# A change to a kernel

A Trainium2 kernel in raw Bass. Each change is traced through the code before it is run; then its result is given, and at the end why.

## The inputs

From the reference program:

~~~python
D_MODEL = 1024
BATCH = 1
SEQ = 256
DEPTH = 1
N_HEADS = 8
HEAD_DIM = 64
ATTN_WIDTH = N_HEADS * HEAD_DIM
ROPE_THETA = 10000.0
MOBA_BLOCK = 256
MOBA_TOPK = 3
Q_CHUNK = 64
SSM_GROUP_SIZE = 16
SSM_GROUPS = 32
SSM_WIDTH = SSM_GROUPS * SSM_GROUP_SIZE
SSM_STATE = 64
DT_MIN = 0.001
DT_MAX = 0.1
IN_WIDTH = SSM_WIDTH + 3 * ATTN_WIDTH + 2 * D_MODEL
N_EXPERTS = 32
TOP_K = 4
D_FF = D_MODEL
SWIGLU_ALPHA = 1.702
SWIGLU_LIMIT = 7.0
MOE_BLOCK = 128
NORM_EPS = 1e-6
NEG_INF = -1e30
DEPTH_2 = 2
N_MIXERS = 2
EPS = 1e-6
NEG_INF_2 = -1e30
MIX_WIDTH = D_MODEL
TOK_WIDTH = 3 * MIX_WIDTH // 4
MEM_WIDTH = MIX_WIDTH // 4
DILATED_GROUPS = ((128, 1), (512, 4), (2048, 16))
ATT_HEAD_DIM = 64
ATT_HEADS = TOK_WIDTH // ATT_HEAD_DIM
HEADS_PER_GROUP = ATT_HEADS // len(DILATED_GROUPS)
BAND_BLOCK = 64
REL_BUCKETS = 32
REL_MAX_DIST = 1024
DN_HEAD_DIM = 128
DN_HEADS = TOK_WIDTH // DN_HEAD_DIM
DN_CONV = 5
DN_CHUNK = 64
MEM_LEN = 256
MEM_HEADS = 4
_drawn_inputs = setup_inputs
def setup_inputs(seed=0):
    out = dict(first_inputs(seed))
    for name, value in second_inputs(seed + 1).items():
        if name != "x":
            out[name + "_2"] = value
    return out
def setup_inputs(seed=0):
    import zlib
    import numpy as np
    out = dict(_drawn_inputs(seed))
    spreads = {}
    factors = {'ssm_lam_re': 64.0,
     'b_gate': 8.0,
     'b_up': 8.0,
     'b_down': 8.0,
     'ssm_b_re': 2.752,
     'ssm_c_re': 5.182,
     'ssm_c_im': 3.054}
    for name, (base, spread) in spreads.items():
        noise = np.random.default_rng([zlib.crc32(name.encode()), seed]).standard_normal(out[name].shape)
        drawn = base * np.exp(spread * noise) if base else spread * noise
        out[name] = jnp.asarray(drawn.astype(out[name].dtype))
    for name, factor in factors.items():
        out[name] = (out[name] * factor).astype(out[name].dtype)
    return out
~~~

## The kernel

This version passes the check below. Parts that the changes do not touch are left out, as marked.

~~~python
from contextlib import ExitStack
import numpy as np
import concourse.bass as bass
from concourse import mybir
P = 128
D = 1024
SEQ = 256
TT = SEQ // P
KD = D // P
EPS = 1e-6
NEG = -1e30
HEADS, HD = 8, 64
# ... lines 13 to 17 left out
E, TOPK, CAP = 32, 4, 64
# ... lines 19 to 21 left out
TW, MW = 768, 256
GROUPS = ((128, 1), (512, 4), (2048, 16))
ATT_HEADS, HPG = 12, 4
BUCKETS, MAX_DIST = 32, 1024
# ... lines 26 to 32 left out
def shape_constants():
# ... lines 34 to 64 left out
    main = np.ascontiguousarray(np.concatenate(cols, 1))
# ... lines 66 to 88 left out
def block_kernel(nc, A, out, names):
# ... lines 90 to 92 left out
    def sem(name):
        return ctx.enter_context(nc.semaphore(name))
# ... lines 95 to 98 left out
    def cols_bc(ap, n):
        return bass.AP(ap.tensor, ap.offset, [list(d) for d in ap.ap] + [[0, n]])
    def rows_bc(ap, n):
        return bass.AP(ap.tensor, ap.offset, [list(ap.ap[0]), [0, n]] + [list(d) for d in ap.ap[1:]])
    class Ordered:
        def __init__(self, eng, own):
            self.eng, self.own, self.n, self.told, self.base = eng, own, 0, {}, None
        def __call__(self, ins, tells=None):
            if tells is None:
                self.n += 1
                ins.then_inc(self.own, 1)
                self.eng.wait_ge(self.own, self.n if self.base is None else self.base + self.n)
# ... lines 111 to 115 left out
    with ctx:
        CON = sb("constants", A["k_main"].shape[1])
        X = sb("x_res", TT * D)
# ... lines 119 to 121 left out
        x3 = X[:, :].rearrange("p (t d) -> p t d", t=TT)
# ... lines 123 to 126 left out
        def bank(b, n=1, rows=P):
            return PS[0:rows, b * 512:(b + n) * 512]
        def ar(at, n, rows=P):
            return AR[0:rows, at:at + n]
        def sm(at, n, rows=P):
            return SM[0:rows, at:at + n]
        ident = con("ident")
        slot_ready = [sem(f"slot_ready{i}") for i in range(SLOTS)]
        pieces = []
        filled = [0] * SLOTS
        def hold(used, count):
            pieces.append((None, used, count))
            return RING[:, (len(pieces) - 1) % SLOTS * SLOT_W:((len(pieces) - 1) % SLOTS + 1) * SLOT_W]
        def piece(src, used, count):
            pieces.append((src, used, count))
            n = len(pieces) - 1
            filled[n % SLOTS] += 1
            shape = [s for s in src.shape][1:]
            w = int(np.prod(shape))
            v = RING[:, (n % SLOTS) * SLOT_W:(n % SLOTS) * SLOT_W + w]
            if len(shape) > 1:
                v = v.rearrange("p (k n) -> p k n", k=shape[0])
            return n, v, filled[n % SLOTS]
        def arrived(pe, pc):
            n, place, loads = pc
            pe.wait_ge(slot_ready[n % SLOTS], 16 * loads)
            return place
        def by_k(w, c0, c1):
            return w[:, c0:c1].rearrange("(k p) n -> p k n", p=P)
        ada_w = A["ada_w"][0]
        w_in = A["w_in"][0]
        (act_order, dve_order) = (sem(n) for n in (
            "act_order", "dve_order"))
# ... lines 160 to 164 left out
        sq_done, ms_done, rt_done = sem("sq_done"), sem("ms_done"), sem("rt_done")
# ... lines 166 to 170 left out
            sem(n) for n in ("bu_ps", "bu_read", "st_ready", "y_ps", "y_ready", "gel_ready"))
# ... lines 172 to 177 stand in the diff
        pc_ada = [piece(by_k(ada_w, n * 512, n * 512 + 512), ada_ps, n + 1) for n in range(6)]
        pc_in = [piece(by_k(w_in, n * 512, n * 512 + 512), proj_ps, n + 1) for n in range(4)]
        pc_ada2 = [piece(by_k(ada_w, n * 512, n * 512 + 512), ada_ps, 6 + 1 + (n - 6) // 4) for n in range(6, 12)]
        pc_gate = [piece(by_k(w_in, (4 + n) * 512, (5 + n) * 512), gate_ps, TT * (n + 1)) for n in range(4)]
        HELD = hold(mod_ps, 2)
        pc_wa = piece(by_k(A["w_attn_branch"][0], 0, D), out_ps, 1)
# ... lines 184 to 189 stand in the diff
        condrep = ar3(3072, 1024, KD)
        gpre, gpost = ar(4096, D), ar(5120, D)
# ... lines 192 to 213 left out
        adaS = HELD[:, 2048:3072]
# ... lines 215 to 220 stand in the diff
        cosR, sinR = sm(320, SEQ), sm(576, SEQ)
# ... lines 222 to 224 left out
        def dma(eng, dst, src, s):
            eng.dma_start(dst, src, allow_slow_non_contiguous=True).then_inc(s, 16)
        def row(ap1):
            return bass.AP(ap1.tensor, ap1.offset, [[0, P]] + [list(d) for d in ap1.ap])
        def stream(sp, first, last):
            for n in range(first, last):
                if n >= SLOTS:
                    sp.wait_ge(pieces[n - SLOTS][1], pieces[n - SLOTS][2])
                src = pieces[n][0]
                if src is None:
                    continue
                shape = list(src.shape)[1:]
                v = RING[:, (n % SLOTS) * SLOT_W:(n % SLOTS) * SLOT_W + int(np.prod(shape))]
# ... lines 238 to 243 stand in the diff
            for g in range(2):
# ... lines 245 to 249 left out
            for n, a in enumerate(("ssm_c_re", "ssm_c_im")):
# ... lines 251 to 256 stand in the diff
            dma(pool, gpre, row(A["mix_pre_g"][0]), mod_in)
            dma(pool, gpost, row(A["mix_post_g"][0]), mod_in)
        def sp_first(sp):
# ... lines 260 to 262 left out
            sp.wait_ge(ssm_in, 16 * 5)
            sp.wait_ge(rope_in, 16)
            stream(sp, 2, FIRST)
        def act_s0(act, o):
# ... lines 267 to 276 left out
            o(act.activation(cosR, cosR, ACT.Sin))
# ... lines 278 to 283 stand in the diff
        def act_tables(act, o, h):
# ... lines 285 to 291 left out
        def quarter_on(dve, o, outp, x, tmp):
# ... lines 293 to 298 stand in the diff
            dve.wait_ge(rope_in, 16)
# ... lines 300 to 382 left out
                m.then_inc(ada_ps, 1)
# ... lines 384 to 389 stand in the diff
                    pe.wait_ge(bc_ev, n - 1)
# ... lines 391 to 395 left out
        def act_rms(act, o, srcs, junk, n):
            for t in range(TT):
                o(act.activation(junk, srcs[t], ACT.Square, accum_out=ssq[:, t:t + 1]), sq_done if t == TT - 1 else None)
            act.wait_ge(ms_done, n)
            o(act.activation(rms, rms, ACT.Sqrt), rt_done)
        def dve_rms(dve, o, n, width=D):
            dve.wait_ge(sq_done, n)
# ... lines 403 to 409 stand in the diff
        D_BASE = 4 * (TURNS.index("delta") + 1)
        def pe_turn(pe, src3, which):
            for t in range(TT):
                pe.wait_ge(nat_ready, TT * TURNS.index(which) + t + 1)
                for b in range(2):
                    for k in range(4):
                        kk = 4 * b + k
                        m = pe.transpose(bank(2 * t + b)[:, k * P:(k + 1) * P], src3[:, t, kk * P:(kk + 1) * P], ident)
                    m.then_inc(turn_ps, 1)
        def act_turned(act, o, dst3, which):
            for t in range(TT):
                for b in range(2):
                    act.wait_ge(turn_ps, turn_base(which) + 2 * t + b + 1)
                    o(act.copy(dst3[:, 4 * b:4 * b + 4, t * P:(t + 1) * P],
                               bank(2 * t + b).rearrange("p (k m) -> p k m", k=4)), turned)
        def pe_after_turn(pe, which):
            pe.wait_ge(turned, turn_base(which) + 4)
# ... lines 427 to 445 left out
        def pe_s2(pe):
# ... lines 447 to 457 left out
            for n in range(2):
                ws = [arrived(pe, pc) for pc in pc_ada2[4 * n:4 * n + 4]]
                for k in range(KD):
                    for j, w in enumerate(ws):
                        m = pe.matmul(bank(n)[32 * j:32 * j + 32, :], cond32[:, k, :], w[:, k, :], start=(k == 0), stop=(k == KD - 1),
                                      tile_position=(0, 32 * j))
                m.then_inc(ada_ps, 1)
        def act_s2(act, o):
# ... lines 466 to 476 left out
            o(act.copy(adaS[:, 0:512], bank(0)), rows_ready)
# ... lines 478 to 483 stand in the diff
                o(dve.tensor_tensor(rtmp, bank(4 + 2 * n, 2).rearrange("p (c s) -> p c s", c=4), rows_bc(sinR, 4), ALU.mult))
# ... lines 485 to 668 left out
        def pe_s5(pe):
# ... lines 670 to 673 left out
            def mod_rows(blocks):
                for n in blocks:
                    j = 32 * (n % 4)
                    one = CON[j:j + 1, names["ones"][0]:names["ones"][0] + P]
# ... lines 678 to 692 stand in the diff
            o(dve.scalar_tensor_tensor(Af, bank(2, 2), 1.0, Af, ALU.add, ALU.add), mod_read)
            o(dve.tensor_tensor(Af, Af, gpre2, ALU.mult))
# ... lines 695 to 708 stand in the diff
        assert SLOTS == 6
        rout_in = sem("rout_in")
        odd_ready = [sem(f"odd_gate_ready{h}") for h in range(2)]
        (mk_ready, pos_ready, wT_ready, bias_in) = (sem(n) for n in (
            "mk_ready", "pos_ready", "wT_ready", "bias_in"))
        ff_ps, x2_ready = sem("ff_ps"), sem("x2_ready")
        class Steps:
            def __init__(self, kind):
                self.p_ready = sem(kind + "_p_ready")
                self.pw_ready = sem(kind + "_pw_ready")
                self.x_ps = sem(kind + "_x_ps")
                self.x_ready = sem(kind + "_x_ready")
                self.pwT_ps = sem(kind + "_pwT_ps")
                self.pwT_ready = sem(kind + "_pwT_ready")
                self.g_ps = sem(kind + "_g_ps")
                self.u_ps = sem(kind + "_u_ps")
                self.gm_ready = sem(kind + "_gm_ready")
                self.sg_ready = sem(kind + "_sg_ready")
                self.a_ready = sem(kind + "_a_ready")
                self.aT_ps = sem(kind + "_aT_ps")
                self.aT_ready = sem(kind + "_aT_ready")
                self.d_ps = sem(kind + "_d_ps")
                self.y_out = sem(kind + "_y_out")
# ... lines 732 to 738 stand in the diff
        rw, rb = ar3(13312, 256, KD), ar(13568, E)
# ... lines 740 to 743 left out
        cnt = ar(14016, E).bitcast(i32)
# ... lines 745 to 751 stand in the diff
        def pool_s6(pool):
# ... lines 753 to 755 left out
            dma(pool, gpre2, row(A["ffn_pre_g"][0]), rout_in)
# ... lines 757 to 766 stand in the diff
            for t in range(TT):
                for k in range(KD):
# ... lines 769 to 774 stand in the diff
            pe.matmul(bank(7)[:, E:2 * E], con("ones"), mk[:, 0, :], start=False, stop=True)
            for t in range(TT):
                m = pe.matmul(bank(7)[:, 2 * E:3 * E], con("ones"), mk[:, t, :], start=(t == 0), stop=(t == 1))
            m.then_inc(router_ps, 1)
            for t in range(TT):
                m = pe.transpose(bank(0, 1, E)[:, t * P:(t + 1) * P], wt[:, t, 0:E], ident)
# ... lines 781 to 787 stand in the diff
                                  start=True, stop=False, skip_group_check=True)
# ... lines 789 to 806 stand in the diff
# ... lines 807 to 812 left out
                o(dve.tensor_scalar(mk[:, t, :], con("experts"), idxf[:, t, 0:1], None, ALU.is_equal))
                for k in range(1, TOPK):
                    o(dve.scalar_tensor_tensor(mk[:, t, :], con("experts"), idxf[:, t, k:k + 1], mk[:, t, :], ALU.is_equal, ALU.add))
# ... lines 816 to 819 left out
            for t in range(TT):
                o(dve.tensor_scalar(wt[:, t, 0:E], con("experts"), idxf[:, t, 0:1], ew[:, t, 0:1], ALU.is_equal, ALU.mult))
                for k in range(1, TOPK):
# ... lines 823 to 829 stand in the diff
# ... lines 830 to 838 left out
        def dve_choose(dve, s, e, r, odd):
# ... lines 840 to 842 left out
            dve.tensor_copy(Ee[odd], ident[0:E, bass.ds(e, 1)].to_broadcast([E, CAP])).then_inc(s.p_ready, 1)
# ... lines 844 to 849 left out
        def dve_glu(dve, s, n):
            dve.wait_ge(s.g_ps, n)
            dve.tensor_scalar(gm, bank(0), LIMIT, None, ALU.min).then_inc(s.gm_ready, 1)
            dve.wait_ge(s.u_ps, n)
# ... lines 854 to 859 left out
        def act_gathered(act, s, n, xT, before=None):
            for b in range(2):
                act.wait_ge(s.x_ps, n * 2 if before is None else before + 1 + b)
                act.copy(xT[:, 4 * b:4 * b + 4, :].rearrange("p k m -> p (k m)"), bank(2 + b)).then_inc(s.x_ready, 1)
        def act_weights(act, s, n, pwT):
            act.wait_ge(s.pwT_ps, n)
            act.copy(pwT, bank(3)[:, 0:SEQ]).then_inc(s.pwT_ready, 1)
# ... lines 867 to 869 left out
        def act_hidden(act, s, n):
            act.wait_ge(s.aT_ps, n)
            act.copy(actT, bank(2)).then_inc(s.aT_ready, 1)
        def act_out(act, s, n):
            act.wait_ge(s.d_ps, n)
            act.copy(Yb, bank(1)).then_inc(s.y_out, 1)
# ... lines 876 to 919 left out
        def pe_main(pe, e, odd, weights):
# ... lines 921 to 924 left out
            pe.wait_ge(main.x_ready, n * 2 + 1)
# ... lines 926 to 935 left out
        def dve_main(dve, e, odd):
            n = e + 1
            dve.wait_ge(main.pwT_ps, n)
            dve_choose(dve, main, e + 1, 0, 1 - odd)
            dve_glu(dve, main, n)
        def pe_further(pe, e, odd, n):
            pe.wait_ge(main.pwT_ready, e + 2)
# ... lines 943 to 955 left out
        def dve_further(dve, e, odd, r, n):
            dve.wait_ge(main.pwT_ps, e + 2)
# ... lines 958 to 969 left out
        def expert_rounds(eng, first_round, extra_round):
            eng.wait_ge(pos_ready, 1)
# ... lines 972 to 978 left out
        def pe_s7(pe):
            def first(i, e, odd):
                def weights(n):
                    for h in range(2):
                        if n == 0:
                            there, before = (odd_ready[h], 0) if odd else (slot_ready[E_SLOT[h]], E_USED[h])
                            pe.wait_ge(there, i * 16 + 16 * (before + 1))
# ... lines 986 to 991 stand in the diff
            pe.wait_ge(main.y_out, E)
# ... lines 993 to 999 left out
        def load_in(sp, name, e, odd=0):
            i = ("w_gate", "w_up", "w_down").index(name)
            w = A[name][0][e:e + 1] if isinstance(e, int) else A[name][0][bass.ds(e, 1)]
            for h in range(2):
                if i < 2:
                    src, dst = w[:, :, h * 512:(h + 1) * 512], (gate_w[odd], up_w)[i][h]
                else:
                    src, dst = w[:, h * 512:(h + 1) * 512, :], down_w[h]
                there = odd_ready[h] if i == 0 and odd else slot_ready[E_SLOT[2 * i + h]]
# ... lines 1009 to 1020 stand in the diff
            def behind(e, i, odd):
                further(sp, e, taken)
                sp.wait_ge(main.u_ps, e + 1)
                sp.wait_ge(extra.s_ps, taken)
                load_in(sp, "w_up", e + 1)
                sp.wait_ge(main.d_ps, e + 1)
# ... lines 1027 to 1033 left out
        def post(dve, o, n, b0, gain, tells, tmp):
            dve_rms(dve, o, n)
            for t in range(TT):
                o(dve.scalar_tensor_tensor(tmp, bank(b0 + 2 * t, 2), rms[:, t:t + 1], gain, ALU.mult, ALU.mult))
# ... lines 1038 to 1071 stand in the diff
                w = A["att_w_out_2"][0]
# ... lines 1073 to 1084 left out
        gA, gB = ar(2048, D), ar(3072, D)
# ... lines 1086 to 1099 stand in the diff
        tmpP = ar(4096, D)
        tmpJ = ar(5120, D)
        PRE = ("attention", "ffn0", "delta", "ffn1")
        def act_pre(act, o, n_rms, k):
            act_rms(act, o, [x3[:, t, :] for t in range(TT)], tmpJ, n_rms)
            act_turned(act, o, hT2, PRE[k])
        def dve_pre(dve, o, n_rms, k, gains):
            dve_rms(dve, o, n_rms)
            dve.wait_ge(gain_in, 16 * gains)
            for t in range(TT):
                o(dve.scalar_tensor_tensor(hn[:, t, :], x3[:, t, :], rms[:, t:t + 1], gA, ALU.mult, ALU.mult), nat_ready)
        def pe_pre(pe, k):
            pe_turn(pe, hn, PRE[k])
            pe_after_turn(pe, PRE[k])
# ... lines 1114 to 1146 stand in the diff
            for t in range(TT):
# ... lines 1148 to 1164 left out
        def pe_ffn(pe, i):
            pe_pre(pe, 2 * i + 1)
            pe.wait_ge(post_done, 2 * (i + 1))
# ... lines 1168 to 1189 left out
        def act_ffn(act, o, i, n_rms):
            act.wait_ge(post_done, 2 * (i + 1))
            act_pre(act, o, n_rms, 2 * i + 1)
            for n in range(11):
                act.wait_ge(gu_ps, 11 * i + n + 1)
                if n >= 2:
                    act.wait_ge(gu_done, 11 * i + n - 1)
                o(act.activation(sil[n % 2], bank(4 + 2 * (n % 2)), ACT.Silu), gu_silu)
            act.wait_ge(dn_ps, 6 * (i + 1))
            act_rms(act, o, [bank(2 * t, 2) for t in range(TT)], tmpJ, n_rms + 1)
        def dve_ffn(dve, o, i, n_rms):
            dve_pre(dve, o, n_rms, 2 * i + 1, 4 * (i + 1))
            for n in range(11):
                dve.wait_ge(gu_silu, 11 * i + n + 1)
                o(dve.tensor_tensor(actF[:, 2 * n:2 * n + 2, :].rearrange("p c s -> p (c s)"), sil[n % 2], bank(5 + 2 * (n % 2)), ALU.mult), gu_done)
            post(dve, o, n_rms + 1, 0, gB, ffn_done, tmpP)
# ... lines 1206 to 1247 stand in the diff
            pe_rows(pe, arrived(pe, pc_at[3]), (2, 3), hT2, KD, proj_ps)
# ... lines 1249 to 1258 left out
            pe.wait_ge(bm_in, 16 * 12)
# ... lines 1260 to 1267 left out
            pe_mem_probs(pe, 0)
# ... lines 1269 to 1275 stand in the diff
                o(act.copy(qkA[:, 4 * n:4 * n + 4, :].rearrange("p c s -> p (c s)"), bank((4, 6, 0)[n], 2)), proj_ev)
# ... lines 1277 to 1290 left out
            act_mem_attention(act, o, 0)
# ... lines 1292 to 1298 stand in the diff
                    n = 4 + 3 * t + g
# ... lines 1300 to 1332 left out
        (onorm_in, on_ready, lev_in, L_ready, t_first, t_ready) = (sem(n) for n in (
# ... lines 1334 to 1352 left out
        LEVELS = 7
        lev_at = names["before"][0]
        levC = CON[:, lev_at:lev_at + LEVELS * 2 * P]
# ... lines 1356 to 1367 left out
        def pool_delta_loads(pool):
            for c in range(CH):
# ... lines 1370 to 1380 stand in the diff
                    masked = 3 * ((LEVELS - 1) * d + n - 1)
# ... lines 1382 to 1387 left out
            dma(pool, onr, row(A["dn_out_norm_2"][0]), onorm_in)
# ... lines 1389 to 1397 stand in the diff
                    pe.matmul(bank(0)[:, t * 24:(t + 1) * 24], hT2[:, k, t * P:(t + 1) * P], w[:, k, 0:24], start=(k == 0), stop=(k == KD - 1))
# ... lines 1399 to 1426 left out
            for b in range(NT):
                if b >= 8:
                    pe.wait_ge(turned, D_BASE + b - 7)
# ... lines 1430 to 1435 left out
            pe.wait_ge(turned, D_BASE + NT)
# ... lines 1437 to 1448 left out
            pe.wait_ge(turned, D_BASE + NT + QT)
# ... lines 1450 to 1462 left out
        def pe_delta(pe, d):
# ... lines 1464 to 1530 left out
            m.then_inc(o_ps, 1)
# ... lines 1532 to 1539 stand in the diff
            def silu(n):
# ... lines 1541 to 1586 left out
            for b in range(3):
                act.wait_ge(turn_ps, D_BASE + NT + QT + b + 1)
                for j in range(4):
# ... lines 1590 to 1596 stand in the diff
            o(act.activation(intra, intra, ACT.Exp), df_exp)
# ... lines 1598 to 1608 left out
            o(act.copy(merge4(wTD), bank(3, 2)[:, 0:DH * P]), uw_ready)
# ... lines 1610 to 1618 stand in the diff
# ... lines 1619 to 1655 left out
            dve.wait_ge(turned, D_BASE + NT + QT)
# ... lines 1657 to 1666 left out
# ... lines 1667 to 1673 stand in the diff
# ... lines 1674 to 1694 left out
            dve.wait_ge(lev_in, 16)
# ... lines 1696 to 1731 left out
        def store_out(sp):
            for t in range(TT):
                sp.wait_ge(ffn_done, 2 + t + 1)
                sp.dma_start(out[0, t * P:(t + 1) * P, :], x3[:, t, :]).then_inc(out_stored, 16)
            sp.wait_ge(out_stored, 16 * TT)
        block = ctx.enter_context(nc.Block())
        @block.sync
# ... lines 1739 to 1752 stand in the diff
# ... lines 1753 to 1755 left out
        def _(act):
# ... lines 1757 to 1761 left out
# ... lines 1762 to 1774 stand in the diff
# ... lines 1775 to 1779 left out
# ... lines 1780 to 1792 stand in the diff
# ... lines 1793 to 1795 left out
# ... lines 1796 to 1802 stand in the diff
# ... lines 1803 to 1805 left out
def kernel(**inputs):
# ... lines 1807 to 1812 left out
    A, fed = {}, {}
    for name, a in arrays.items():
        fed[f"in_{name}"] = a
        A[name] = nc.dram_tensor(f"in_{name}", a.shape, mybir.dt.from_np(a.dtype), kind="ExternalInput").ap()
# ... lines 1817 to 1820 left out
~~~

## The check

Each version is built for the chip and then run in the instruction-level simulator with its race detector on. The run must end, and the outputs must be finite and agree with the reference within bounds. A version can fail by a data race, a semaphore race, a deadlock, NaN or inf, wrong values, a read of memory that it has not written, or a refusal by the build. The simulator fills memory that was never written with NaN and refuses most reads of bytes that still belong to an earlier tile.

## Change 1, to the kernel above

~~~diff
--- before.py
+++ after.py
@@ -172,6 +172,8 @@
         ys_ready = sem("ys_ready")
         (gate_ready, x1_ready) = (sem(n) for n in (
             "gate_ready", "x1_ready"))
+        (hot_in, neg_ready, bv_ready, bv_stored, mem_in, mkv_ps, mem_ready, mkv_ready) = (sem(n) for n in (
+            "hot_in", "neg_ready", "bv_ready", "bv_stored", "mem_in", "mkv_ps", "mem_ready", "mkv_ready"))
         (gate_ps, mod_ps, mod_read, rows_ready, c_in) = (sem(n) for n in ("gate_ps", "mod_ps", "mod_read", "rows_ready", "c_in"))
         (turn_ps, turned, nat_ready, fn_asked, fn_done, proj_ev, out_ps, router_ps) = (sem(n) for n in (
             "turn_ps", "turned", "nat_ready", "fn_asked", "fn_done", "proj_ev", "out_ps", "router_ps"))
@@ -184,6 +186,8 @@
         pc_glu = piece(by_k(A["ssm_w_glu"][0], 0, SW), out_ps, 2)
         pc_ws = piece(by_k(A["w_ssm_branch"][0], 0, D), out_ps, 3)
         pc_out = [piece(by_k(A["w_out"][0], n * 512, n * 512 + 512), out_ps, 3 + n + 1) for n in range(2)]
+        assert hold(mod_ps, 2) is not None
+        pc_mem = [piece(by_k(A["mem_w_kv_2"][i], 0, 2 * MW), mkv_ps, i + 1) for i in range(2)]
         def ar3(at, n, k):
             return ar(at, n).rearrange("p (k m) -> p k m", k=k)
         shm, Am, GTm = ar(0, D), ar(D, D), ar(2 * D, D)
@@ -215,6 +219,16 @@
         gel, sglu, ysT = ar3(10240, 1024, SQ), ar3(11264, 1024, SQ), ar3(12288, 1024, SQ)
         mgd, mtmp = ar3(16384, 2048, TT), ar(18432, 1024)
         mgT = ar3(6144, 2048, KD)
+        hotS, relS = ar(18432, 3 * 2 * SEQ, BUCKETS + 1), ar(19968, ATT_HEADS, BUCKETS + 1)
+        bvS = ar(20480, 2 * SEQ)
+        mem_nat = ar3(20480, 2048, TT)
+        mem_T = [ar3(8192, 2048, KD), ar3(14336, 2048, KD)]
+        kvNow = ar(21504, 1024)
+        kvKept = CON[:, names["before"][0]:names["before"][0] + 1024]
+        def kv_of(x):
+            return x[:, 0:512].rearrange("p (c s) -> p c s", c=2), x[:, 512:1024].rearrange("p (t n) -> p t n", t=TT)
+        kvM = [ar(4096 + 1024 * i, 1024) for i in range(2)]
+        mem_g = sm(1136, 2 * KD).rearrange("p (i k) -> p i k", i=2)
         c_col, cond = sm(0, KD), sm(8, KD)
         (lam_re, lam_im, dt_c, mag, th, frq, tc, lbr, lbi, cr, ci, den, fhi, flo) = (sm(16 + 16 * n, SJ) for n in range(14))
         dcol, ssq, rms = sm(256, SQ), sm(260, TT), sm(262, TT)
@@ -238,6 +252,29 @@
                 if len(shape) > 1:
                     v = v.rearrange("p (k n) -> p k n", k=shape[0])
                 sp.dma_start(v, src).then_inc(slot_ready[n % SLOTS], 16)
+        bv_dram = nc.dram_tensor("band_bias", [ATT_HEADS, 2 * SEQ], f32, kind="Internal").ap()
+        def pool_bias_loads(pool):
+            pool.wait_ge(neg_ready, 1)
+            dma(pool, hotS, A["k_hot"], hot_in)
+            dma(pool, relS[0:BUCKETS, :], A["rel_bias_2"], hot_in)
+        def pool_bias_store(pool):
+            pool.wait_ge(bv_ready, 3)
+            for g in range(3):
+                dma(pool, bv_dram[HPG * g:HPG * (g + 1), :], bvS[32 * g:32 * g + HPG, :], bv_stored)
+            pool.wait_ge(bv_stored, 16 * 3)
+        def dve_bias(dve, o):
+            o(dve.memset(relS, NEG), neg_ready)
+        def pe_bias(pe):
+            pe.wait_ge(hot_in, 32)
+            for g in range(3):
+                m = pe.matmul(bank(7)[32 * g:32 * g + HPG, :], relS[:, HPG * g:HPG * g + HPG], hotS[:, g * 2 * SEQ:(g + 1) * 2 * SEQ],
+                              start=True, stop=True, tile_position=(0, 32 * g))
+            m.then_inc(router_ps, 1)
+            pe.wait_ge(bv_ready, 3)
+        def act_bias(act, o):
+            act.wait_ge(router_ps, 1)
+            for g in range(3):
+                o(act.copy(bvS[32 * g:32 * g + HPG, :], bank(7)[32 * g:32 * g + HPG, :]), bv_ready)
         def pool_s0(pool):
             for s, a in ((lam_re, "ssm_lam_re"), (lam_im, "ssm_lam_im")):
                 dma(pool, s, A[a][0].rearrange("(j g) s -> (g s) j", g=2), par_in)
@@ -251,6 +288,8 @@
                 dma(pool, craw[n], A[a][0].rearrange("(q r) c s -> (r c) q s", q=SQ), ssm_in)
             dma(pool, dcol, A["ssm_d"][0].rearrange("(q p) -> p q", p=P), ssm_in)
             dma(pool, sinR.bitcast(i32), row(A["positions"][0]), rope_in)
+            pool_bias_loads(pool)
+            dma(pool, mem_g, A["mem_norm_2"].rearrange("i (k p) -> p i k", p=P), mem_in)
             dma(pool, x3, A["x"][0].rearrange("(t p) d -> p t d", p=P), x_in)
             for n, d in enumerate((shm, Am, GTm)):
                 dma(pool, d, row(A["ada_b"][0][n * D:(n + 1) * D]), mod_in)
@@ -278,6 +317,7 @@
             o(act.activation(sinR, sinR, ACT.Sin), rope_tab)
             act.wait_ge(x_in, 16)
             act_rms(act, o, [x3[:, t, :] for t in range(TT)], hT[:, 0:4, :].rearrange("p k m -> p (k m)"), 1)
+            act_bias(act, o)
             for n in range(4):
                 act.wait_ge(bc_ps, n + 1)
                 o(act.copy(BC[n], bank(6 + n % 2).rearrange("p (q m) -> p q m", q=SQ)), bc_ev)
@@ -293,6 +333,7 @@
             o(dve.tensor_scalar(tmp, x, 0.25, None, ALU.is_gt))
             return dve.scalar_tensor_tensor(outp, x, 0.25, tmp, ALU.add, ALU.subtract)
         def dve_s0(dve, o):
+            dve_bias(dve, o)
             dve.wait_ge(cond_silu, 1)
             o(dve.tensor_copy(condrep, cols_bc(cond, P)))
             o(dve.tensor_copy(cond32, cols_bc(cond, 32)), cond_ready)
@@ -384,6 +425,7 @@
         def pe_s0(pe):
             pe.wait_ge(cond_ready, 1)
             pe_ada(pe, pc_ada, 0)
+            pe_bias(pe)
             for n in range(4):
                 pe.wait_ge(bc_ready, n + 1)
                 if n >= 2:
@@ -403,7 +445,7 @@
             o(dve.tensor_scalar(rms, ssq, 1.0 / width, EPS, ALU.mult, ALU.add), ms_done)
             dve.wait_ge(rt_done, n)
             o(dve.reciprocal(rms, rms))
-        TURNS = ("mixer", "merged", "experts", "memory0", "attention", "ffn0", "memory1", "delta", "ffn1")
+        TURNS = ("mixer", "merged", "memory", "experts", "attention", "ffn0", "delta", "ffn1")
         NT, QT, OT = 9, 6, 3
         def turn_base(which):
             return 4 * TURNS.index(which) + (NT + QT + OT if which == "ffn1" else 0)
@@ -478,6 +520,7 @@
             o(act.copy(adaS[0:64, 512:1024], bank(1)[0:64, :]), rows_ready)
         def dve_s2(dve, o):
             dve.wait_ge(rope_tab, 1)
+            dve.wait_ge(bv_stored, 16 * 3)
             for n, (raw, dst) in enumerate(((qraw, qT), (kraw, kT))):
                 dve.wait_ge(rot_ps, n + 1)
                 o(dve.tensor_tensor(dst, raw.rearrange("p (c s) -> p c s", c=4), rows_bc(cosR, 4), ALU.mult))
@@ -678,15 +721,35 @@
                     m = pe.matmul(bank(n % 4), one, adaS[j:j + 1, n // 4 * 512:(n // 4 + 1) * 512], start=True, stop=True, tile_position=(j, 0))
                 m.then_inc(mod_ps, 1)
             pe_rows(pe, arrived(pe, pc_out[0]), (4, 6), mgT, KD, out_ps)
+            pe_turn(pe, mem_nat, "memory")
+            pe_after_turn(pe, "memory")
             mod_rows(range(4))
             pe_rows(pe, arrived(pe, pc_out[1]), (5, 7), mgT, KD, out_ps)
             pe.wait_ge(mod_read, 1)
             mod_rows(range(4, 6))
+            pe_kv(pe, 0)
+        def pe_kv(pe, i):
+            w = arrived(pe, pc_mem[i])
+            pe.wait_ge(mem_ready, 2)
+            for c in range(2):
+                for k in range(KD):
+                    pe.matmul(bank(2)[:, c * SEQ:(c + 1) * SEQ], w[:, k, c * P:(c + 1) * P], mem_T[i][:, k, :], start=(k == 0), stop=(k == KD - 1))
+            for t in range(TT):
+                for k in range(KD):
+                    m = pe.matmul(bank(3)[:, t * MW:(t + 1) * MW], mem_T[i][:, k, t * P:(t + 1) * P], w[:, k, MW:2 * MW],
+                                  start=(k == 0), stop=(k == KD - 1))
+            m.then_inc(mkv_ps, 1)
+        def act_kv(act, o, i):
+            act.wait_ge(mkv_ps, i + 1)
+            o(act.copy(kvM[i], bank(2, 2)), mkv_ready)
         def dve_s5(dve, o):
             dve.wait_ge(out_ps, 3)
             for t in range(TT):
                 o(dve.tensor_tensor(mtmp, sgs[:, t, :], bank(4 + 2 * t, 2), ALU.mult))
                 o(dve.tensor_tensor(mgd[:, t, :], mgd[:, t, :], mtmp, ALU.add), nat_ready)
+            dve_rms(dve, o, 2)
+            for t in range(TT):
+                o(dve.tensor_scalar(mem_nat[:, t, :], mem_nat[:, t, :], rms[:, t:t + 1], None, ALU.mult), nat_ready)
             dve.wait_ge(rout_in, 16 * 7)
             dve.wait_ge(mod_ps, 1)
             o(dve.tensor_tensor(Bf, Bf, bank(0, 2), ALU.add))
@@ -695,14 +758,17 @@
             dve.wait_ge(mod_ps, 2)
             o(dve.tensor_tensor(GTf, GTf, bank(0, 2), ALU.add))
             o(dve.tensor_tensor(GTf, GTf, gpost2, ALU.mult))
-            dve_rms(dve, o, 2)
+            dve_rms(dve, o, 3)
             for t in range(TT):
                 o(dve.scalar_tensor_tensor(mtmp, bank(4 + 2 * t, 2), rms[:, t:t + 1], GTm, ALU.mult, ALU.mult))
                 o(dve.tensor_tensor(x3[:, t, :], x3[:, t, :], mtmp, ALU.add), x1_ready)
         def act_s5(act, o):
             act_turned(act, o, mgT, "merged")
+            act.wait_ge(mem_in, 32)
+            act_rms(act, o, [mem_nat[:, t, :] for t in range(TT)], ar(10240, D), 2)
+            act_turned(act, o, mem_T[0], "memory")
             act.wait_ge(out_ps, 5)
-            act_rms(act, o, [bank(4 + 2 * t, 2) for t in range(TT)], ar(10240, D), 2)
+            act_rms(act, o, [bank(4 + 2 * t, 2) for t in range(TT)], ar(10240, D), 3)
         FIRST = len(pieces)
         E_SLOT = [(FIRST + i) % SLOTS for i in range(SLOTS)]
         E_USED = [filled[s] for s in E_SLOT]
@@ -732,7 +798,7 @@
                 self.s_ps = sem(kind + "_s_ps")
         main, extra = Steps("first"), Steps("further")
         Bf, Af, GTf = ar(0, D), ar(D, D), ar(12288, D)
-        gpre2, gpost2 = ar(11264, D), ar(4096, D)
+        gpre2, gpost2 = ar(11264, D), ar(19456, D)
         odd_gate = [ar(0, SLOT_W), ar(8192, SLOT_W)]
         h2 = ar3(6144, 2048, TT)
         h2T = ar3(8192, 2048, KD)
@@ -745,7 +811,7 @@
         wT = ar(14048, SEQ, E)
         bgs, bus, bds = ar(14336, FF, E), ar(15360, FF, E), ar(16384, D, E)
         Psel, Pw = ar3(17408, 256, TT), ar3(17664, 256, TT)
-        PwT, Ee = [ar(17920, SEQ), ar(5648, SEQ)], [ar(18176 + CAP * n, CAP, E) for n in range(2)]
+        PwT, Ee = [ar(17920, SEQ), ar(14048, SEQ)], [ar(18176 + CAP * n, CAP, E) for n in range(2)]
         XT = ar3(18432, 1024, KD)
         XTf, PwTf = ar3(16384, 1024, KD), ar(13312, SEQ)
         gm, um, sg, act_, actT, Yb = (ar(19456 + 512 * n, 512) for n in range(6))
@@ -757,10 +823,19 @@
             dma(pool, gpost2, row(A["ffn_post_g"][0]), rout_in)
             dma(pool, rw, A["router_w"][0].rearrange("(k p) e -> p k e", p=P), rout_in)
             dma(pool, rb, row(A["router_b"][0]), rout_in)
+            pool.wait_ge(nat_ready, 2 * TT)
+            dma(pool, mem_nat, A["mem_2"][0].rearrange("(t p) d -> p t d", p=P), mem_in)
+            pool.wait_ge(turned, turn_base("memory") + 4)
+            for i in (1, 0):
+                pool.tensor_tensor(mem_T[i], mem_T[0], cols_bc(mem_g[:, i, :], SEQ), ALU.mult).then_inc(mem_ready, 1)
             pool.wait_ge(x1_ready, 1)
-            for d, a in ((bgs, "b_gate"), (bus, "b_up"), (bds, "b_down")):
+            dma(pool, bds, A["b_down"][0], bias_in)
+            pool.wait_ge(bias_in, 16)
+            pool.wait_ge(mkv_ps, 2)
+            for d, a in ((bgs, "b_gate"), (bus, "b_up")):
                 dma(pool, d, A[a][0], bias_in)
         def pe_s6(pe):
+            pe.wait_ge(mkv_ready, 1)
             pe_turn(pe, h2, "experts")
             pe_after_turn(pe, "experts")
             pe.wait_ge(rout_in, 16 * 7)
@@ -769,6 +844,7 @@
                     m = pe.matmul(bank(6)[:, t * E:(t + 1) * E], h2T[:, k, t * P:(t + 1) * P], rw[:, k, :],
                                   start=(k == 0), stop=(k == KD - 1))
             m.then_inc(router_ps, 1)
+            pe_kv(pe, 1)
             pe.wait_ge(mk_ready, 1)
             pe.matmul(bank(7)[:, 0:E], con("before"), mk[:, 0, :], start=True, stop=True)
             pe.matmul(bank(7)[:, E:2 * E], con("before"), mk[:, 1, :], start=True, stop=False)
@@ -781,7 +857,7 @@
             m.then_inc(router_ps, 1)
             pe.wait_ge(wT_ready, 1)
             pe.wait_ge(pos_ready, 1)
-            pe.wait_ge(bias_in, 48)
+            pe.wait_ge(bias_in, 16)
             for t in range(TT):
                 for d in range(2):
                     m = pe.matmul(bank(4 + 2 * t + d), wT[:, t * P:(t + 1) * P], bds[:, d * 512:(d + 1) * 512],
@@ -789,18 +865,20 @@
             m.then_inc(extra.s_ps, 1)
         def act_s6(act, o):
             act.wait_ge(x1_ready, 2)
-            act_rms(act, o, [x3[:, t, :] for t in range(TT)], ar(10240, D), 3)
+            act_rms(act, o, [x3[:, t, :] for t in range(TT)], ar(10240, D), 4)
+            act_kv(act, o, 0)
             act_turned(act, o, h2T, "experts")
             act.wait_ge(fn_asked, 1)
             o(act.activation(ew, ew, ACT.Exp), fn_done)
-            act.wait_ge(router_ps, 3)
+            act_kv(act, o, 1)
+            act.wait_ge(router_ps, 4)
             o(act.copy(wT, bank(0, 1, E)[:, 0:SEQ]), wT_ready)
         def dve_s6(dve, o):
-            dve_rms(dve, o, 3)
+            dve_rms(dve, o, 4)
             for t in range(TT):
                 o(dve.scalar_tensor_tensor(h2[:, t, :], x3[:, t, :], rms[:, t:t + 1], Af, ALU.mult, ALU.mult))
                 o(dve.tensor_tensor(h2[:, t, :], h2[:, t, :], Bf, ALU.add), nat_ready)
-            dve.wait_ge(router_ps, 1)
+            dve.wait_ge(router_ps, 2)
             o(dve.tensor_tensor(lg, bank(6)[:, 0:2 * E].rearrange("p (t e) -> p t e", t=TT), rows_bc(rb, TT), ALU.add))
             for t in range(TT):
                 o(dve.max(top8[:, t, :], lg[:, t, :]))
@@ -823,7 +901,7 @@
                     o(dve.tensor_scalar(eqt, con("experts"), idxf[:, t, k:k + 1], ew[:, t, k:k + 1], ALU.is_equal, ALU.mult))
                     last = dve.tensor_tensor(wt[:, t, 0:E], wt[:, t, 0:E], eqt, ALU.add)
                     o(last, mk_ready if (t, k) == (TT - 1, TOPK - 1) else None)
-            dve.wait_ge(router_ps, 2)
+            dve.wait_ge(router_ps, 3)
             o(dve.memset(posm, 0.0))
             o(dve.memset(wt[:, :, E:E + 1], 0.0))
             o(dve.scalar_tensor_tensor(posm[:, :, 0:E], bank(7)[:, 0:2 * E].rearrange("p (t e) -> p t e", t=TT), 1.0, mk, ALU.add, ALU.mult))
@@ -986,6 +1064,7 @@
                         else:
                             pe.wait_ge(slot_ready[E_SLOT[2 * n + h]], e * 16 + 16 * (E_USED[2 * n + h] + 1))
                 pe_main(pe, e, odd, weights)
+            pe.wait_ge(bias_in, 48)
             pe_gather(pe, main, 1)
             pe_weights(pe, main, 1)
             expert_rounds(pe, first, lambda e, odd, r, n: pe_further(pe, e, odd, n))
@@ -1009,12 +1088,13 @@
                 sp.dma_start(dst, src.rearrange("a (k p) n -> p (a k) n", p=P)).then_inc(there, 16)
         def sp_s7(sp):
             for i, name in enumerate(("w_gate", "w_up", "w_down")):
+                if name == "w_down":
+                    sp.wait_ge(router_ps, 2)
+                    load_in(sp, "w_gate", 1, 1)
                 for h in range(2):
                     used = pieces[FIRST - SLOTS + 2 * i + h]
                     sp.wait_ge(used[1], used[2])
                 load_in(sp, name, 0)
-            sp.wait_ge(router_ps, 1)
-            load_in(sp, "w_gate", 1, 1)
             sp.wait_ge(pos_ready, 1)
             taken = sp.alloc_register("further_SP")
             sp.reg_mov(taken, 1)
@@ -1038,34 +1118,30 @@
                 o(dve.tensor_tensor(x3[:, t, :], x3[:, t, :], tmp, ALU.add), tells)
         def act_s8(act, o):
             act.wait_ge(ff_ps, 1)
-            act.wait_ge(bv_stored, 16)
-            act_rms(act, o, [bank(4 + 2 * t, 2) for t in range(TT)], ar(10240, D), 4)
+            o(act.copy(kvNow, kvM[0]), mkv_ready)
+            o(act.copy(kvKept, kvM[1]))
+            act_rms(act, o, [bank(4 + 2 * t, 2) for t in range(TT)], ar(10240, D), 5)
         def dve_s8(dve, o):
-            post(dve, o, 4, 4, GTf, x2_ready, ar(4096, D))
+            post(dve, o, 5, 4, GTf, x2_ready, ar(0, D))
         def pe_s8(pe):
             for t in range(TT):
                 for d in range(2):
                     m = pe.matmul(bank(4 + 2 * t + d), con("zero_rows", E), bgs[:, d * 512:(d + 1) * 512],
                                   start=False, stop=True, skip_group_check=True)
             m.then_inc(ff_ps, 1)
-        (mem_in, mkv_ps, mkv_ready, gain_in) = (sem(n) for n in (
-            "mem_in", "mkv_ps", "mkv_ready", "gain_in"))
+        gain_in = sem("gain_in")
         (post_done, gu_ps, gu_silu, gu_done, dn_ps, ffn_done) = (sem(n) for n in (
             "post_done", "gu_ps", "gu_silu", "gu_done", "dn_ps", "ffn_done"))
-        (hot_in, bv_ready, bv_stored, bm_in) = (sem(n) for n in (
-            "hot_in", "bv_ready", "bv_stored", "bm_in"))
-        out_stored, neg_ready = sem("out_stored"), sem("neg_ready")
-        pc_at_ffn = []
-        pc_mem, pc_ao, pc_gu, pc_dn = [], [], [], []
+        bm_in, out_stored = sem("bm_in"), sem("out_stored")
+        pc_ao, pc_gu, pc_dn = [], [], []
         MOE_PIECES = SLOTS
         LAST = FIRST + MOE_PIECES
         def moe_last():
             for i in range(SLOTS):
-                pieces.append((None, (main.g_ps, main.u_ps, main.d_ps)[i // 2], E))
+                pieces.append((None, (main.g_ps, main.u_ps, main.d_ps)[i // 2], E - 1 if i < 2 else E))
                 filled[E_SLOT[i]] += E // 2 if i < 2 else E
         moe_last()
         def layer_pieces(i):
-            pc_mem.append(piece(by_k(A["mem_w_kv_2"][i], 0, 2 * MW), mkv_ps, i + 1))
             if i == 0:
                 w = A["att_w_in_2"][0]
                 pc_at.extend(piece(by_k(w, n * 512, n * 512 + 512), proj_ps, 4 + n + 1) for n in range(5))
@@ -1086,14 +1162,12 @@
         hn = ar3(6144, 2048, TT)
         yA = ar3(6144, 2048, KD)
         hT2 = ar3(8192, 2048, KD)
-        mem_nat, mem_n, mem_T, mem_g = ar3(15360, 2048, TT), ar3(17408, 2048, TT), ar3(19456, 2048, KD), ar(4096, D)
-        kmT, vm = ar3(21504, 512, 2), ar3(22016, 512, TT)
+        kmT, vm = kv_of(kvNow)
         prob3 = [ar(4096, 1024), ar(5120, 1024), ar(8192, 1024)]
         qkA = ar3(10240, 3072, 12)
         vA = ar3(13312, 1536, TT)
         qmA = ar3(14848, 512, 2)
         BM = [[ar3(15360 + 1024 * (3 * t + g), 1024, HPG) for g in range(3)] for t in range(TT)]
-        hotS, relS, bvS = ar(4096, 3 * 2 * SEQ, BUCKETS + 1), ar(5632, ATT_HEADS, BUCKETS + 1), ar3(4096, 1536, 3)[0:HPG]
         mx3, dn3, em3, mxx = ar3(9216, 12, 3), ar3(9228, 12, 3), ar3(9240, 12, 3), ar(9252, HPG)
         actF = ar3(10240, FC2 * SEQ, FC2)
         sil = [ar(16384, 512), ar(16896, 512)]
@@ -1114,33 +1188,6 @@
         def pool_gains(pool, i, names2):
             for d, a in zip((gA, gB), names2):
                 dma(pool, d, row(A[a][i]), gain_in)
-        def pool_mem(pool, i):
-            dma(pool, mem_nat, A["mem_2"][0].rearrange("(t p) d -> p t d", p=P), mem_in)
-            dma(pool, mem_g, row(A["mem_norm_2"][i]), mem_in)
-        def act_mem(act, o, i, n_rms):
-            act.wait_ge(mem_in, 32 * (i + 1))
-            act_rms(act, o, [mem_nat[:, t, :] for t in range(TT)], tmpJ, n_rms)
-            act_turned(act, o, mem_T, f"memory{i}")
-            act.wait_ge(mkv_ps, i + 1)
-            o(act.copy(kmT.rearrange("p c s -> p (c s)"), bank(4)))
-            o(act.copy(vm.rearrange("p t n -> p (t n)"), bank(5)), mkv_ready)
-        def dve_mem(dve, o, i, n_rms):
-            dve.wait_ge(mem_in, 32 * (i + 1))
-            dve_rms(dve, o, n_rms)
-            for t in range(TT):
-                o(dve.scalar_tensor_tensor(mem_n[:, t, :], mem_nat[:, t, :], rms[:, t:t + 1], mem_g, ALU.mult, ALU.mult), nat_ready)
-        def pe_mem(pe, i):
-            pe_turn(pe, mem_n, f"memory{i}")
-            pe_after_turn(pe, f"memory{i}")
-            w = arrived(pe, pc_mem[i])
-            for c in range(2):
-                for k in range(KD):
-                    pe.matmul(bank(4)[:, c * SEQ:(c + 1) * SEQ], w[:, k, c * P:(c + 1) * P], mem_T[:, k, :], start=(k == 0), stop=(k == KD - 1))
-            for t in range(TT):
-                for k in range(KD):
-                    m = pe.matmul(bank(5)[:, t * MW:(t + 1) * MW], mem_T[:, k, t * P:(t + 1) * P], w[:, k, MW:2 * MW],
-                                  start=(k == 0), stop=(k == KD - 1))
-            m.then_inc(mkv_ps, 1)
         def half_head(x, c0, i):
             return x[HD * (i % 2):HD * (i % 2) + HD, c0 + i // 2, :]
         def pe_mem_scores(pe, i, qm):
@@ -1206,42 +1253,20 @@
         def pool_ffn(pool, i):
             pool.wait_ge(post_done, 2 * (i + 1))
             pool_gains(pool, i, ("norm_ffn_pre_2", "norm_ffn_post_2"))
-        bv_dram = nc.dram_tensor("band_bias", [ATT_HEADS, 2 * SEQ], f32, kind="Internal").ap()
-        def pool_bias(pool):
-            pool.wait_ge(pos_ready, 1)
-            pool.wait_ge(neg_ready, 1)
-            dma(pool, hotS, A["k_hot"], hot_in)
-            dma(pool, relS[0:BUCKETS, :], A["rel_bias_2"], hot_in)
-            pool.wait_ge(bv_ready, 1)
-            dma(pool, bv_dram.rearrange("(g h) r -> h g r", g=3), bvS, bv_stored)
-            pool.wait_ge(bv_stored, 16)
         def pool_s9(pool):
             pool.wait_ge(x2_ready, 2)
             pool_gains(pool, 0, ("norm_mix_pre_2", "norm_mix_post_2"))
-            pool_mem(pool, 0)
-            pool.wait_ge(mkv_ready, 1)
+            pool.wait_ge(ff_ps, 1)
             for t in range(TT):
                 for g in range(3):
                     for a in range(2):
                         src = bass.AP(bv_dram.tensor, bv_dram.offset + (HPG * g + a) * 2 * SEQ + SEQ - (t + 1) * P,
                                       [[1, P], [2 * 2 * SEQ, 2], [1, SEQ]])
                         dma(pool, BM[t][g][:, 2 * a:2 * a + 2, :], src, bm_in)
-        def dve_bias(dve, o):
-            o(dve.memset(relS, NEG), neg_ready)
-        def pe_bias(pe):
-            pe.wait_ge(hot_in, 32)
-            for g in range(3):
-                m = pe.matmul(bank(g, 1, HPG), relS[:, HPG * g:HPG * g + HPG], hotS[:, g * 2 * SEQ:(g + 1) * 2 * SEQ], start=True, stop=True)
-            m.then_inc(router_ps, 1)
-            pe.wait_ge(bv_ready, 1)
-        def act_bias(act, o):
-            act.wait_ge(router_ps, 4)
-            o(act.copy(bvS.rearrange("h g r -> h (g r)"), bank(0, 3, HPG)), bv_ready)
         def pe_s9(pe):
             pe.wait_ge(x2_ready, 2)
-            pe_mem(pe, 0)
             pe_pre(pe, 0)
-            pe.wait_ge(mkv_ready, 1)
+            pe.wait_ge(mkv_ready, 3)
             pe_cols(pe, arrived(pe, pc_at[0]), 4, hT2, KD, proj_ps)
             pe_cols(pe, arrived(pe, pc_at[1]), 6, hT2, KD, proj_ps)
             pe_cols(pe, arrived(pe, pc_at[2]), 0, hT2, KD, proj_ps)
@@ -1269,7 +1294,7 @@
             pe.wait_ge(pv_ev, 12)
             pe_out(pe, 0)
         def act_s9(act, o):
-            act_mem(act, o, 0, 5)
+            act.wait_ge(x2_ready, 2)
             act_pre(act, o, 6, 0)
             for n in range(3):
                 act.wait_ge(proj_ps, 4 + n + 1)
@@ -1292,7 +1317,6 @@
             act.wait_ge(out_ps, 7)
             act_rms(act, o, [bank(4 + 2 * t, 2) for t in range(TT)], tmpJ, 7)
         def dve_s9(dve, o):
-            dve_mem(dve, o, 0, 5)
             dve_pre(dve, o, 6, 0, 2)
             for t in range(TT):
                 for g in range(3):
@@ -1370,11 +1394,11 @@
                 dma(pool, taps[:, c, :], A["dn_conv_2"][0][:, c * P:(c + 1) * P].rearrange("k p -> p k"), dl_in)
             dma(pool, alog, row(A["dn_a_log_2"][0].rearrange("d h -> (d h)")), dl_in)
             dma(pool, dtb, row(A["dn_dt_bias_2"][0].rearrange("d h -> (d h)")), dl_in)
-            dma(pool, levC, A["k_levels"], lev_in)
         def pool_s11(pool):
             pool.wait_ge(ffn_done, 2)
             pool_gains(pool, 1, ("norm_mix_pre_2", "norm_mix_post_2"))
-            pool_mem(pool, 1)
+            pool.wait_ge(mkv_ready, 4)
+            dma(pool, levC, A["k_levels"], lev_in)
             for d in range(2):
                 pool.wait_ge(L_ready, d + 1)
                 for n in range(1, LEVELS):
@@ -1389,9 +1413,8 @@
         DL_IN = 16 * (CH + 2)
         def pe_s11(pe):
             pe.wait_ge(ffn_done, 2)
-            pe_mem(pe, 1)
             pe_pre(pe, 2)
-            pe.wait_ge(mkv_ready, 2)
+            pe.wait_ge(mkv_ready, 4)
             w = arrived(pe, pc_dw[0])
             for t in range(TT):
                 for k in range(KD):
@@ -1532,8 +1555,8 @@
             pe.wait_ge(o_read, d + 1)
         def act_s11(act, o):
             act.wait_ge(ffn_done, 2)
-            act_mem(act, o, 1, 10)
-            act_pre(act, o, 11, 2)
+            o(act.copy(kvNow, kvKept), mkv_ready)
+            act_pre(act, o, 10, 2)
             def raw(n):
                 act.wait_ge(proj_ps, 10 + n + 1)
                 o(act.copy(rawP[:, 4 * n:4 * n + 4, 2:2 + SEQ], bank((4, 0, 2, 4)[n], 2).rearrange("p (c s) -> p c s", c=4)), proj_ev)
@@ -1590,7 +1613,7 @@
                     t, h = (4 * b + j) // DH, (4 * b + j) % DH
                     o(act.copy(yA[:, h, t * P:(t + 1) * P], bank(b)[:, j * P:(j + 1) * P]), turned if j == 3 else None)
             act.wait_ge(out_ps, 9)
-            act_rms(act, o, [bank(4 + 2 * t, 2) for t in range(TT)], tmpJ, 12)
+            act_rms(act, o, [bank(4 + 2 * t, 2) for t in range(TT)], tmpJ, 11)
         def act_delta(act, o, d):
             second = 1 - d
             act.wait_ge(df_ready, 2 * d + 1)
@@ -1610,9 +1633,8 @@
             act.wait_ge(st_ps, d + 1)
             o(act.copy(merge4(stD), bank(5, 2)[:, 0:DH * P]), s_out)
         def dve_s11(dve, o):
-            dve_mem(dve, o, 1, 10)
             dve.wait_ge(dl_in, DL_IN)
-            dve_pre(dve, o, 11, 2, 6)
+            dve_pre(dve, o, 10, 2, 6)
             o(dve.memset(spread(rawP[:, 0, 0:1], [PADW, CH], [1, TAPS // 2]), 0.0))
             o(dve.memset(spread(rawP[:, 0, SEQ + TAPS // 2:SEQ + TAPS // 2 + 1], [PADW, CH], [1, TAPS // 2]), 0.0))
             for t in range(TT):
@@ -1667,7 +1689,7 @@
             o(dve.tensor_tensor(oN, oN, rows_bc(onr, NM), ALU.mult))
             dve.wait_ge(fn_done, 8)
             o(dve.tensor_tensor(merge4(oN), merge4(oN), merge4(zN), ALU.mult), on_ready)
-            post(dve, o, 12, 4, gB, post_done, tmpP)
+            post(dve, o, 11, 4, gB, post_done, tmpP)
         def dve_delta(dve, o, d):
             first, second = (0, 1) if d == 0 else (1, 0)
             def per(x):
@@ -1739,14 +1761,15 @@
         def _(sp):
             sp_first(sp)
             sp_s7(sp)
+            stream(sp, LAST, LAST + 2)
             sp.wait_ge(ff_ps, 1)
-            stream(sp, LAST, len(pieces))
+            stream(sp, LAST + 2, len(pieces))
             store_out(sp)
         @block.gpsimd
         def _(pool):
             pool_s0(pool)
+            pool_bias_store(pool)
             pool_s6(pool)
-            pool_bias(pool)
             pool_s9(pool)
             pool_ffn(pool, 0)
             pool_delta_loads(pool)
@@ -1762,13 +1785,12 @@
             act_s3(act, o)
             act_s5(act, o)
             act_s6(act, o)
-            act_bias(act, o)
             act_s7(act)
             act_s8(act, o)
             act_s9(act, o)
             act_ffn(act, o, 0, 8)
             act_s11(act, o)
-            act_ffn(act, o, 1, 13)
+            act_ffn(act, o, 1, 12)
         @block.vector
         def _(dve):
             o = Ordered(dve, dve_order)
@@ -1780,13 +1802,12 @@
             dve_s3(dve, o)
             dve_s5(dve, o)
             dve_s6(dve, o)
-            dve_bias(dve, o)
             dve_s7(dve)
             dve_s8(dve, o)
             dve_s9(dve, o)
             dve_ffn(dve, o, 0, 8)
             dve_s11(dve, o)
-            dve_ffn(dve, o, 1, 13)
+            dve_ffn(dve, o, 1, 12)
         @block.tensor
         def _(pe):
             pe_s0(pe)
@@ -1796,7 +1817,6 @@
             pe_s3(pe)
             pe_s5(pe)
             pe_s6(pe)
-            pe_bias(pe)
             pe_s7(pe)
             pe_s8(pe)
             pe_s9(pe)
~~~

### Trace

1. The hunks in order.
   - Semaphores for the bias and memory work move up, and `mem_ready` is new.
   - Pieces: a second `hold` and two `pc_mem` pieces come before FIRST.
   - Buffers: hotS 18432, relS 19968, bvS 20480, mem_nat 20480, mem_T at 8192 and 14336, kvNow 21504, kvKept in CON, kvM at 4096 and 5120, mem_g in SM.
   - The band bias moves to s0 in bank 7, with `tile_position`.
   - TURNS is reordered. dve_s2 waits on bv_stored.
   - s5 gains the memory norm, its transpose and pe_kv(0) in banks 2 and 3. The rms numbers move.
   - gpost2 goes to 19456 and PwT[1] to 14048.
   - s6 gains GpSimd scaling, split bias loads and pe_kv(1). The router_ps counts rise by one.
   - s7 reorders the odd gate load. s8 copies kv. moe_last uses E-1 for the gates.
   - s9 and s11 lose their memory blocks, and levC loads later. The SP streams two pieces early.

2. Ring. Indices: ada 0-5, in 6-9, ada2 10-15, gate 16-19, HELD 20, wa 21, glu 22, ws 23, out 24-25, new hold 26, mem 27-28, so FIRST is 29. HELD is slot 2 and 26%6 is 2, so adaS keeps its slot. The stream at n=26 waits for mod_ps 2, then skips. Piece 27 follows, and pe_kv(0) needs it only after `mod_rows(range(4, 6))`. There is no cycle.

3. Expert slots are 5,0,1,2,3,4. `pieces[FIRST - SLOTS + 2 * i + h]` gives ws, out0, out1, hold, mem0, mem1. The down weights wait for mkv_ps 1 and 2. pe_kv(1) supplies 2 in s6, before any expert, and depends on no down load.

4. Is E-1 safe for the early gate pieces? LAST is 35, and pieces 35 and 36 take slots 5 and 0, the even gates. Expert 30 is their last user, so g_ps 31 covers its main round. Further rounds of expert 30 could read the slot later. The SP passes `further(sp, e, taken)` and `sp.wait_ge(extra.s_ps, taken)` in `behind` before loading w_up of e+1. Expert 31's up load therefore stands behind expert 30's further rounds. Expert 31's own gate is in odd_gate. The suspicion closes on those lines.

5. Bias in s0. DVE memsets relS and gives neg_ready. The pool then issues two loads, reaching hot_in 32. The required ssm_in and rope_in loads are issued earlier, so `stream(sp, 2, FIRST)` is not held by them. PE runs pe_ada, then three matmuls into bank 7 partitions 0, 32 and 64, M=4, K=33. The width is 512 fp32, one bank. Each output start agrees with its column tile. router_ps becomes 1, ACT copies three times, and `pe.wait_ge(bv_ready, 3)` protects bank 7 from the bc matmuls that follow. ACT stands after act_rms 1, which needs DVE only.

6. The store writes rows 4g..4g+4 from partitions 32g, so the DRAM order `(g h) r` is the old one. bv_stored reaches 48, which is the value pool and DVE wait for. Other s0 users of 18432..20992 are in the left-out lines; the printed lines show no overlap in time.

7. Turns. memory is index 2, so nat_ready is 5 and 6, turn_ps 9..12 and turned 12. experts has base 12. delta is index 6, D_BASE 28, and ffn1 starts at 28+18=46. DVE signals in the order merged, memory, experts, attention, ffn0, delta.

8. Memory in s5. `pool.wait_ge(nat_ready, 2 * TT)` is 4, after the last sgs read. The mem_nat load brings mem_in to 32 together with mem_g, and ACT waits for 32. sq_done 2 then orders DVE, which scales in place after ACT's squares. The junk at 10240 is written after DVE has passed out_ps 3, so the gel matmuls are over. The transposes use banks 0-3, already drained by the merged turn, and pe_after_turn precedes mod_rows.

9. GpSimd scaling: i=1 writes mem_T[1] from unscaled mem_T[0], then i=0 scales in place. Can the second write overtake the first read? Both use the same partitions in the same layout. The Trainium skill, in the GPSIMD reference, says that core k starts instruction N+1 once it finishes its share of N, and its warning concerns partitions of a different core. Each core here touches only its own. The second reads no byte the first wrote. mem_g is ordered through turned 12, since ACT had waited for mem_in 32. PE waits for mem_ready 2.

10. PSUM for kv. pe_kv(0) writes banks 2 and 3 after mod_read 1, which follows DVE's read of `bank(2, 2)`. DVE may meanwhile read banks 0 and 1 for GTf, which are different banks. ACT drains 2 and 3 at act_kv(0), and `pe.wait_ge(mkv_ready, 1)` precedes the experts transposes. h2T overwrites mem_T[0] only after act_kv(0) saw mkv_ps 1. pe_kv(1) follows the drained turn. ACT copies it before wT, and PE waits for wT_ready before s7.

11. router_ps: bias 1, router 2, counts 3, wT transposes 4. DVE waits for 2 and 3, ACT for 4, SP for 2. All agree. fn_asked depends on router 2, with no cycle through act_kv(1).

12. Biases: bds goes alone to bias_in 16, and the pool waits for it before the others, so PE's 16 is unambiguous. bgs and bus cover mem_T[1] (14336..16384) and wait for mkv_ps 2. `pe.wait_ge(bias_in, 48)` precedes the gathers.

13. Space. kvM 4096..6144 lies between odd_gate[0] (to 4096) and h2 (from 6144). PwT[1] 14048..14304 ends below 14336 and covers wT, whose PE read comes before the first odd pwT_ps. gpost2 19456..20480 lies over gm and um, written only in s7; it is loaded after pool_bias_store, so hotS and relS are dead. mem_g ends at SM column 1152, and the SM width is left out.

14. s8: ff_ps 1 follows all PE reads of actT and Yb and the zero_rows matmul. ACT then writes kvNow and kvKept. DVE's scratch at 0..1024 avoids kvM, and odd_gate[0] is finished. BM ends at 15360+6*1024=21504, exactly where kvNow begins. tmpJ at 5120 is written by ACT after its own kvM[1] copy.

15. kvKept spans 1024 columns from `before`, inside levC's 1792. levC now waits for mkv_ready 4, which ACT raises with the copy back. Whether s9 uses another constant in those columns rests on left-out names. mkv_ready runs 1, 2, 3, 4, matching every wait. PE's attention reads of kvNow end before the s11 copy, through ffn_done.

16. Rms numbers: x 1, memory 2, out 3, x1 4, s8 5, then 6,7 / 8,9 / 10,11 / 12,13. Both engines match. gain_in stays at 2, 4, 6, 8. bm_in is still 12 loads.

17. No fault is found. The riskiest new access is the early overwrite of the even gate slots, closed by `sp.wait_ge(extra.s_ps, taken)` ahead of expert 31's up load. Next is the in-place scaling of mem_T[0]. What remains is layout in left-out lines: s0 to s3 use of 18432 and above, the SM width, and constants near `before`. The forecast is a pass.

Verdict before the run: it passes the check (chance of passing: 81 in 100).

### Result

The version passed the check.

## Why change 1 passed

A near version failed with a data race:

~~~text
RaceCondition: Single-core race (core 0)
WRITE(x_res) without proper synchronization with prior op READ(x_res) which is Activation instruction #291, but this WRITE is only synchronized with Activation instructions through #290.
Prior Instruction I-1000 : ACT Activation wait:S[rt_done]>=5 out=[dt.float32@arena_set+5120:[[22600, 128], [1, 1024]], dt.float32@smalls_set+260:[[1280, 128], [1, 1]]] in=[dt.float32@x_res_set:[[2048, 128], [1, 1024]], 0, 1, 0] func=ActivationFunctionType.Square  update:S[act_order]++1
[cut]
~~~

From that version to this one:

~~~diff
--- before.py
+++ after.py
@@ -1295,4 +1295,5 @@
             pe_out(pe, 0)
         def act_s9(act, o):
+            act.wait_ge(x2_ready, 2)
             act_pre(act, o, 6, 0)
             for n in range(3):
~~~

The easiest break is the start of ACT's stage 9. `act_pre(act, o, 6, 0)` squares `x3`, which DVE's stage 8 `post` updates with `o(dve.tensor_tensor(x3[:, t, :], x3[:, t, :], tmp, ALU.add), tells)`. In the old kernel ACT first ran `act_mem`. Its `mem_in` wait was met only by loads that the pool issued after `pool.wait_ge(x2_ready, 2)`, so ACT was ordered behind DVE indirectly. The change deletes `act_mem`, moves the pool's memory loads to earlier stages, and puts `act.wait_ge(x2_ready, 2)` at the start of `act_s9`. `x2_ready` is raised by those very DVE additions, so 2 means both halves are written.

The near version lacks only that line. Its message names an ACT Square, input `x_res`, output `arena` at 5120 (`tmpJ`), accumulator at `smalls` 260 (`ssq`). That is the first half of `act_pre`. Having finished `act_rms` for count 5, ACT read `x_res` while DVE, released by `rt_done` 5, could still write it. The message does not print the writer; it is likely the `post` addition. The rule comes from code and message: each engine has its own stream, and no wait joined the read to the write. The overview page of the Trainium skill says that engines synchronize only through semaphores.

The trace in hindsight. The forecast was right, but the deciding line was never examined. Step 1 records only that "s9 and s11 lose their memory blocks", and step 16 matches rms numbers without asking what orders ACT's count 6 read behind DVE's `x3` writes. Step 17 ranks the gate slots and the `mem_T[0]` scaling as riskiest.

Step 5 is false in "act_rms 1, which needs DVE only": `act.wait_ge(x_in, 16)` stands before it, and the pool issues that load after `pool_bias_loads`. No cycle follows, since DVE gives `neg_ready` first.

Steps 6, 13 and 15 rested on left-out lines. The pass settles for the simulator the use of 18432 upward, the SM width and the constants near `before`. A chip was not run.

To carry over. When a block is removed from an engine's stream, list what its waits ordered indirectly, here ACT behind DVE through a pool load, and check that the next read of the shared buffer is still ordered behind the writer, by a wait of its own or indirectly.
